# A change to a kernel

A Trainium2 kernel in raw Bass for eight cores. Each change is traced through the code before it is run; then its result is given, and at the end why.

## The reference

~~~python
import jax, jax.numpy as jnp
from jax import lax
import numpy as np
D_MODEL = 1024
BATCH = 8
SEQ = 2048
DEPTH = 1
MLA_HEADS = 8
MLA_NOPE = 64
MLA_ROPE = 32
MLA_V = 64
Q_LORA = 384
KV_LORA = 256
ROPE_THETA = 10000.0
SWA_HEADS = 8
SWA_KV_HEADS = 2
SWA_HEAD_DIM = 64
WINDOW = 128
Q_BLOCK = 128
D_FF = 4 * D_MODEL
EPS = 1e-6
MIX_WIDTH = MLA_HEADS * MLA_V + SWA_HEADS * SWA_HEAD_DIM
SWA_Q_COLS = SWA_HEADS * SWA_HEAD_DIM
SWA_KV_COLS = SWA_KV_HEADS * SWA_HEAD_DIM
IN_COLS = Q_LORA + KV_LORA + MLA_ROPE + SWA_Q_COLS + 2 * SWA_KV_COLS
N_MOD = 6
kernel_name = "hybrid_mla_swa_sink_alibi_sqrelu_adaln"
def rmsnorm(x, g):
    xf = x.astype(jnp.float32)
    y = xf * lax.rsqrt(jnp.mean(xf * xf, axis=-1, keepdims=True) + EPS)
    return (y * g.astype(jnp.float32)).astype(x.dtype)
def rope(x, pos):
    r = x.shape[-1]
    freqs = ROPE_THETA ** (-jnp.arange(0, r, 2, dtype=jnp.float32) / r)
    ang = pos[:, None] * freqs[None, :]
    cos = jnp.cos(ang)[None, :, None, :]
    sin = jnp.sin(ang)[None, :, None, :]
    xf = x.astype(jnp.float32)
    x1, x2 = xf[..., : r // 2], xf[..., r // 2:]
    out = jnp.concatenate([x1 * cos - x2 * sin, x1 * sin + x2 * cos], axis=-1)
    return out.astype(x.dtype)
def alibi_slopes(n):
    return jnp.asarray([2.0 ** (-8.0 * (h + 1) / n) for h in range(n)], dtype=jnp.float32)
def mla_group(q_lat, kv_lat, k_rope, g_qa, w_qb, g_kva, w_kvb):
    b, s, _ = q_lat.shape
    q = jnp.einsum('bsr,rhd->bshd', rmsnorm(q_lat, g_qa), w_qb)
    kv = jnp.einsum('bsr,rhd->bshd', rmsnorm(kv_lat, g_kva), w_kvb)
    pos = jnp.arange(s, dtype=jnp.float32)
    q_nope = q[..., :MLA_NOPE]
    q_pe = rope(q[..., MLA_NOPE:], pos)
    k_nope = kv[..., :MLA_NOPE]
    v = kv[..., MLA_NOPE:]
    k_pe = rope(k_rope[:, :, None, :], pos)[:, :, 0, :]
    scale = (MLA_NOPE + MLA_ROPE) ** -0.5
    nb = s // Q_BLOCK
    qn_b = q_nope.reshape(b, nb, Q_BLOCK, MLA_HEADS, MLA_NOPE).transpose(1, 0, 2, 3, 4)
    qp_b = q_pe.reshape(b, nb, Q_BLOCK, MLA_HEADS, MLA_ROPE).transpose(1, 0, 2, 3, 4)
    kpos = jnp.arange(s)
    def block(args):
        i, qn, qp = args
        sc = (jnp.einsum('bqhd,bkhd->bhqk', qn, k_nope).astype(jnp.float32)
              + jnp.einsum('bqhd,bkd->bhqk', qp, k_pe).astype(jnp.float32)) * scale
        qpos = i * Q_BLOCK + jnp.arange(Q_BLOCK)
        causal = kpos[None, :] <= qpos[:, None]
        sc = jnp.where(causal[None, None], sc, -jnp.inf)
        p = jax.nn.softmax(sc, axis=-1).astype(v.dtype)
        return jnp.einsum('bhqk,bkhd->bqhd', p, v)
    out = lax.map(block, (jnp.arange(nb), qn_b, qp_b))
    return out.transpose(1, 0, 2, 3, 4).reshape(b, s, MLA_HEADS * MLA_V)
def swa_group(q, k, v, sinks):
    b, s, _ = q.shape
    nb = s // Q_BLOCK
    grp = SWA_HEADS // SWA_KV_HEADS
    qb = q.reshape(b, nb, Q_BLOCK, SWA_KV_HEADS, grp, SWA_HEAD_DIM)
    kb = k.reshape(b, nb, Q_BLOCK, SWA_KV_HEADS, SWA_HEAD_DIM)
    vb = v.reshape(b, nb, Q_BLOCK, SWA_KV_HEADS, SWA_HEAD_DIM)
    zpad = jnp.zeros_like(kb[:, :1])
    kw = jnp.concatenate([jnp.concatenate([zpad, kb[:, :-1]], axis=1), kb], axis=2)
    vw = jnp.concatenate([jnp.concatenate([zpad, vb[:, :-1]], axis=1), vb], axis=2)
    sc = jnp.einsum('bnqkgd,bnjkd->bnkgqj', qb, kw).astype(jnp.float32) * (SWA_HEAD_DIM ** -0.5)
    qi = jnp.arange(Q_BLOCK)[:, None] + Q_BLOCK
    kj = jnp.arange(2 * Q_BLOCK)[None, :]
    dist = qi - kj
    blk = jnp.arange(nb)
    valid = ((dist >= 0) & (dist < WINDOW))[None] & ((blk[:, None, None] > 0) | (kj[None] >= Q_BLOCK))
    slopes = alibi_slopes(SWA_HEADS).reshape(SWA_KV_HEADS, grp)
    sc = sc - slopes[:, :, None, None] * dist.astype(jnp.float32)[None, None]
    sc = jnp.where(valid[None, :, None, None], sc, -jnp.inf)
    sink = jnp.broadcast_to(sinks.astype(jnp.float32).reshape(1, 1, SWA_KV_HEADS, grp, 1, 1),
                            sc.shape[:-1] + (1,))
    p = jax.nn.softmax(jnp.concatenate([sc, sink], axis=-1), axis=-1)[..., :-1]
    out = jnp.einsum('bnkgqj,bnjkd->bnqkgd', p.astype(v.dtype), vw)
    return out.reshape(b, s, SWA_Q_COLS)
def setup_inputs(seed: int = 0) -> dict:
    key = jax.random.key(seed)
    ks = jax.random.split(key, 20)
    n = jax.random.normal
    f32 = jnp.float32
    return {
        "x": n(ks[0], (BATCH, SEQ, D_MODEL), f32),
        "c": n(ks[1], (BATCH, D_MODEL), f32),
        "w_ada": n(ks[2], (DEPTH, D_MODEL, N_MOD * D_MODEL), f32) * D_MODEL ** -0.5,
        "b_ada": n(ks[3], (DEPTH, N_MOD * D_MODEL), f32) * 0.02,
        "norm_mix_g": 1.0 + 0.05 * n(ks[4], (DEPTH, D_MODEL), f32),
        "w_in": n(ks[5], (DEPTH, D_MODEL, IN_COLS), f32) * D_MODEL ** -0.5,
        "g_qa": 1.0 + 0.05 * n(ks[6], (DEPTH, Q_LORA), f32),
        "w_qb": n(ks[7], (DEPTH, Q_LORA, MLA_HEADS, MLA_NOPE + MLA_ROPE), f32) * Q_LORA ** -0.5,
        "g_kva": 1.0 + 0.05 * n(ks[8], (DEPTH, KV_LORA), f32),
        "w_kvb": n(ks[9], (DEPTH, KV_LORA, MLA_HEADS, MLA_NOPE + MLA_V), f32) * KV_LORA ** -0.5,
        "sinks": 0.5 * n(ks[10], (DEPTH, SWA_HEADS), f32),
        "w_o": n(ks[11], (DEPTH, MIX_WIDTH, D_MODEL), f32) * MIX_WIDTH ** -0.5,
        "norm_mlp_g": 1.0 + 0.05 * n(ks[12], (DEPTH, D_MODEL), f32),
        "w_up": n(ks[13], (DEPTH, D_MODEL, D_FF), f32) * D_MODEL ** -0.5,
        "w_down": n(ks[14], (DEPTH, D_FF, D_MODEL), f32) * D_FF ** -0.5,
        "final_g": 1.0 + 0.05 * n(ks[15], (D_MODEL,), f32),
    }
def reference(x, c, w_ada, b_ada, norm_mix_g, w_in, g_qa, w_qb, g_kva, w_kvb, sinks,
              w_o, norm_mlp_g, w_up, w_down, final_g):
    o1 = Q_LORA
    o2 = o1 + KV_LORA
    o3 = o2 + MLA_ROPE
    o4 = o3 + SWA_Q_COLS
    o5 = o4 + SWA_KV_COLS
    silu_c = jax.nn.silu(c)
    for l in range(DEPTH):
        mod = jnp.einsum('bd,de->be', silu_c, w_ada[l]) + b_ada[l]
        sh1, sc1, g1, sh2, sc2, g2 = jnp.split(mod[:, None, :], N_MOD, axis=-1)
        h = rmsnorm(x, norm_mix_g[l]) * (1.0 + sc1) + sh1
        proj = jnp.einsum('bsd,de->bse', h, w_in[l])
        y_mla = mla_group(proj[..., :o1], proj[..., o1:o2], proj[..., o2:o3],
                          g_qa[l], w_qb[l], g_kva[l], w_kvb[l])
        y_swa = swa_group(proj[..., o3:o4], proj[..., o4:o5], proj[..., o5:], sinks[l])
        mix = jnp.concatenate([y_mla, y_swa], axis=-1)
        x = x + g1 * jnp.einsum('bse,ed->bsd', mix, w_o[l])
        h = rmsnorm(x, norm_mlp_g[l]) * (1.0 + sc2) + sh2
        u = jnp.square(jax.nn.relu(jnp.einsum('bsd,df->bsf', h, w_up[l])))
        x = x + g2 * jnp.einsum('bsf,fd->bsd', u, w_down[l])
    return rmsnorm(x, final_g)
~~~

## The kernel

This version passes the check below. Parts that the changes do not touch are left out, as marked.

~~~python
import numpy as np
import concourse.bass as bass
import concourse.mybir as mybir
from concourse.bass_utils import run_bass_kernel_spmd
from contextlib import ExitStack
F32 = mybir.dt.float32
BF16 = mybir.dt.bfloat16
ALU = mybir.AluOpType
AF = mybir.ActivationFunctionType
T = 2048
D = 1024
NT = 16
KC = 8
NG = 4
EPS = 1e-6
NEG = -1.0e6
PH_ALL = "sa012x3yce"
def _sz(dt):
    return 2 if dt == BF16 else 4
class Alloc:
    def __init__(self, name, lo, hi, phases):
        self.name, self.lo, self.hi, self.phases = name, lo, hi, phases
        self.bufs = []
        self.overl = []
class Buf:
    __slots__ = ("name", "alloc", "w", "r", "dsem", "dcnt")
    def __init__(self, name, alloc=None):
        self.name, self.alloc = name, alloc
        self.w = None
        self.r = []
        self.dsem = None
        self.dcnt = 0
        if alloc is not None:
            alloc.bufs.append(self)
class Op:
    __slots__ = ("eng", "fn", "deps", "sig", "cnt", "dma", "dbuf", "dval")
    def __init__(self, eng, fn):
        self.eng, self.fn = eng, fn
        self.deps = []
        self.sig = False
        self.cnt = 0
        self.dma = False
        self.dbuf = None
        self.dval = 0
class Sched:
    ENGS = ["pe", "act", "dve", "pool", "sp"]
    def __init__(self):
        self.ops = {e: [] for e in self.ENGS}
        self.final = []
    def _add_dep(self, op, d, kind):
        if d is None or d is op:
            return
        if (not d.dma) and d.eng == op.eng:
            if op.eng == "pe" or op.eng == "sp":
                return
        op.deps.append((d, d.dbuf.dcnt if d.dma else 0))
# ... lines 57 to 74 left out
    def op(self, eng, fn, r=(), w=()):
        o = Op(eng, fn)
        self._collect(o, r, w)
        self.ops[eng].append(o)
        return o
    def dma(self, q, fn, key, r=(), w=()):
        o = Op(q, fn)
        o.dma = True
        o.dbuf = key
        self._collect(o, r, w)
        key.dcnt += 16
        o.dval = key.dcnt
        self.ops[q].append(o)
        return o
    def emit(self, nc, es, block, handles):
        sem_budget = [0]
        def newsem(name):
            sem_budget[0] += 1
            return es.enter_context(nc.semaphore(name))
        esem = {e: newsem("s_" + e) for e in ["pe", "act", "dve", "pool"]}
# ... lines 95 to 145 left out
        def _(h):
            run("pe", h)
        @block.scalar
        def _(h):
            run("act", h)
        @block.vector
        def _(h):
            run("dve", h)
        @block.gpsimd
        def _(h):
            run("pool", h)
        @block.sync
        def _(h):
            run("sp", h)
class Arena:
    def __init__(self, nbytes, plan):
        self.nbytes, self.plan = nbytes, plan
        self.allocs = []
        self.t = None
    def alloc(self, name, nbytes, phases):
        nbytes = (nbytes + 63) // 64 * 64
        lo = self.plan[name] if self.plan is not None else 0
        a = Alloc(name, lo, lo + nbytes, phases)
        if self.plan is not None:
            for o in self.allocs:
                if o.lo < a.hi and a.lo < o.hi:
                    assert not set(o.phases) & set(a.phases), (o.name, a.name)
                    o.overl.append(a)
                    a.overl.append(o)
        self.allocs.append(a)
        return a
# ... lines 177 to 223 left out
SBUF_BYTES = 207 * 1024
def build_program(plan=None):
    nc = bass.Bass("TRN2", target_bir_lowering=False)
    S = Sched()
    AR = Arena(SBUF_BYTES, plan)
    def din(name, shape, dt=F32):
        return nc.dram_tensor(name, list(shape), dt, kind="ExternalInput").ap()
# ... lines 231 to 244 left out
    out_d = nc.dram_tensor("out", [NG * 128, KC * 512], F32, kind="ExternalOutput").ap()
    es = ExitStack()
    with es:
        AR.t = es.enter_context(nc.sbuf_tensor("arena", [128, AR.nbytes // 2], BF16))
        PS = es.enter_context(nc.psum_tensor("ps", [128, 8, 512], F32))
        bankb = [Buf(f"bank{i}") for i in range(8)]
        def bk(i, rows=None, cols=None):
            r0, r1 = rows if rows else (0, 128)
            c0, c1 = cols if cols else (0, 512)
            return PS[r0:r1, i, c0:c1]
        def region(name, shape, dtype, phases):
            free = 1
            for s in shape[1:]:
                free *= s
            a = AR.alloc(name, free * _sz(dtype), phases)
            return a, AR.ap(a, shape, dtype)
        def tile1(name, shape, dtype, phases):
            a, v = region(name, shape, dtype, phases)
            return v, Buf(name, a)
        IDENTB, bIDENT = tile1("identb", [128, 128], BF16, PH_ALL)
        ONESB, bONES = tile1("onesb", [128, 128], BF16, PH_ALL)
        EPSC, bEPS = tile1("epsc", [128, 1], F32, PH_ALL)
        a_MOD, MODCOL = region("modcol", [128, 48], F32, PH_ALL)
        bMOD = [Buf(f"mod{j}", a_MOD) for j in range(24)]
        COLS, bCOLS = tile1("cols", [128, 96], F32, PH_ALL)
        CCOL, BADA, GQKV, SINK = COLS[:, 0:8], COLS[:, 8:56], COLS[:, 80:85], COLS[:, 88:96]
        GCOLS = COLS[:, 56:80].rearrange("p (a b) -> p a b", a=3, b=8)
# ... lines 272 to 280 left out
        WUP, bWUP, WDN, bWDN = [], [], [], []
        def mlp_weights(pu, pd):
            i = len(WUP)
            v, b = tile1(f"WUP{i}", [128, 8, 1024], BF16, pu)
            WUP.append(v)
            bWUP.append(b)
            v, b = tile1(f"WDN{i}", [128, 8, 1024], BF16, pd)
            WDN.append(v)
            bWDN.append(b)
# ... lines 290 to 294 left out
        SQ2, bSQ2 = [], []
        NSQ2 = 11
# ... lines 297 to 301 left out
        RX2, bRX2 = tile1("RX2", [128, 512], F32, "ce")
# ... lines 303 to 312 left out
        X1T, bX1, bX1D = [], [], []
# ... lines 314 to 320 left out
        UT, bUT = [], []
# ... lines 322 to 359 left out
        NQ = 10
# ... lines 361 to 382 left out
        NSQ = 6
# ... lines 384 to 399 left out
        TK = [LATF[:, i, :] for i in range(2)]
# ... lines 401 to 421 left out
        PSTR = AR.nbytes // 2
        arena_handle = AR.t
        def rap(off, dims, parts=128):
            return bass.AP(tensor=arena_handle, offset=off, ap=[[PSTR, parts]] + [list(d) for d in dims])
        def v_tile_out(t):
            return rap(V_E0[t // 4] + (t % 4) * 768, [[192, 4], [128, 2], [1, 64]])
        def vaug(t, h):
            return rap(V_E0[t // 4] + (t % 4) * 768 + (h // 2) * 192 + (0 if h % 2 == 0 else 64), [[1, 128]])
        def swv_tile_out(t):
            return rap(SWV_E0 + t * 192, [[128, 2], [1, 64]])
        def swvaug(t, kv):
            return rap(SWV_E0 + t * 192 + (0 if kv == 0 else 64), [[1, 128]])
        def bcast_row(d_ap, n):
            return bass.AP(tensor=d_ap.tensor, offset=d_ap.offset, ap=[[0, 128], [1, n]])
        def mm(bank, rows, cols, lhsT, rhs, start, stop, r):
            S.op("pe", lambda h: h.matmul(bk(bank, rows, cols), lhsT=lhsT, rhs=rhs, start=start, stop=stop),
                 r=r, w=[bankb[bank]])
        def rstd_rows(bank, dst, bdst, nf):
            S.op("act", lambda h: h.activation(out=dst, in_=bk(bank), func=AF.Ln, scale=1.0 / nf, bias=EPSC),
                 r=[bankb[bank], bEPS], w=[bdst])
            S.op("act", lambda h: h.activation(out=dst, in_=dst, func=AF.Exp, scale=-0.5), r=[bdst], w=[bdst])
        def copy_on(eng, out, in_, r, w):
            if eng == "act":
                S.op("act", lambda h: h.activation(out=out, in_=in_, func=AF.Copy), r=r, w=w)
            else:
                S.op(eng, lambda h: h.tensor_copy(out=out, in_=in_), r=r, w=w)
        def ada_dma(n2, slot):
            S.dma("pool", lambda h: h.dma_start(out=WAD[slot].rearrange("p a b -> p (a b)"),
                                                in_=wada_d[n2 * 128:(n2 + 1) * 128, :]), bWAD[slot], w=[bWAD[slot]])
        def ada_items(n2, slot, bank, nxt=None):
            items = []
            for half in range(2):
                def go(half=half):
                    for k in range(8):
                        mm(bank, None, (half, half + 1), WAD[slot][:, k, half * 128:(half + 1) * 128], SILU[:, k:k + 1],
                           k == 0, k == 7, [bSILU, bWAD[slot]])
                    if half == 1:
                        S.op("dve", lambda h: h.tensor_tensor(out=MODCOL[:, 2 * n2:2 * n2 + 2], in0=bk(bank, None, (0, 2)),
                                                              in1=BADA[:, 2 * n2:2 * n2 + 2], op=ALU.add),
                             r=[bankb[bank], bCOLS], w=[bMOD[n2]])
                        if nxt is not None:
                            ada_dma(nxt, slot)
# ... lines 464 to 466 left out
        def x_dma(G, after=()):
            for i in range(2):
                S.dma("sp", lambda h, i=i: h.dma_start(
                    out=XT[:, 4 * i:4 * i + 4, :].rearrange("p a b -> p (a b)"),
                    in_=xt_d[G * 128:(G + 1) * 128, i * 2048:(i + 1) * 2048]), bXD[i], r=list(after),
                      w=[bXD[i]] + bXT[4 * i:4 * i + 4])
        bankr = [Buf(f"bankr{i}") for i in range(8)]
        def x_square(k):
            S.op("act", lambda h: h.activation(out=SQX[k], in_=XT[:, k, :], func=AF.Square),
                 r=[bXD[k // 4], bXT[k]], w=[bSQX[k]])
        def x_sum(k, bank):
            mm(bank, None, None, ONESB, SQX[k], k == 0, k == 7, [bONES, bSQX[k]])
            if k == 7:
                rstd_rows(bank, RX, bRX, D)
        def x_scale(k, i=1):
            S.op("dve", lambda h: h.scalar_tensor_tensor(out=HTG[i][:, k, :], in0=XT[:, k, :], scalar=GC1[:, k:k + 1],
                                                         in1=RX, op0=ALU.mult, op1=ALU.mult),
                 r=[bXD[k // 4], bXT[k], bRX, bGC1], w=[bHTG[i][k]])
        class Rot:
            def __init__(self, banks):
                self.banks, self.i = banks, 0
            def next(self):
                b = self.banks[self.i % len(self.banks)]
                self.i += 1
                return b
# ... lines 492 to 497 left out
                def go(i=i, l=l, rr_=rr_, bufs=bufs):
                    if i == 0:
                        st["b"] = rot.next()
                    mm(st["b"], rows, cols, l, rr_, i == 0, i == n - 1, bufs)
                    if i == n - 1:
                        if hold[0] is None:
                            after(st["b"])
                        else:
                            hold[0].append(lambda: after(st["b"]))
                items.append(go)
            return items
        def proj(rot, blk, after, G):
            HT, bHT = HTG[min(G, 1)], bHTG[min(G, 1)]
            return group(rot, None, None, [(WIN[blk][:, k, :], HT[:, k, :], [bWIN[blk], bHT[k]]) for k in range(8)], after)
        def it(fs, cost=1.0, tag=None):
            return [(cost, f, tag if i == len(fs) - 1 else None) for i, f in enumerate(fs)]
        def swa_streams(G, rot):
            def plus(eng, out, in_, m, r, w):
                if eng == "act":
                    S.op("act", lambda h: h.activation(out=out, in_=in_, func=AF.Identity, bias=BCOL[:, m:m + 1]), r=r + [bBCOL], w=w)
                else:
                    S.op("dve", lambda h: h.tensor_scalar(out=out, in0=in_, scalar1=BCOL[:, m:m + 1], scalar2=None, op0=ALU.add),
                         r=r + [bBCOL], w=w)
            def swk_after(b):
                plus("act" if G == 0 else "dve", SWK[:, G * 512:(G + 1) * 512], bk(b), 5, [bankb[b]], [bSWK[G]])
            def swq_after(c4):
                def f(b):
                    plus("act" if c4 % 2 == 0 or G == 0 else "dve", SWQ[:, :, c4, :],
                         bk(b).rearrange("p (a b) -> p a b", a=4, b=128), 6 + c4, [bankb[b]], [bSWQ[c4]])
                return f
            def swv_after(t):
                def f(b):
                    S.op("dve", lambda h: h.tensor_tensor(
                        out=swv_tile_out(t), in0=bk(b, None, (0, 128)).rearrange("p (a b) -> p a b", a=2, b=64),
                        in1=BIASV.rearrange("p (a b) -> p a b", a=2, b=64), op=ALU.add), r=[bankb[b], bBIASV], w=[bSWV[t]])
                return f
# ... lines 534 to 543 left out
        def ada_stream(n2, rot):
            nxt = n2 + 2 if n2 + 2 < 24 else None
            st = {}
            def half(i):
                if i == 0:
                    st["it"] = ada_items(n2, n2 % 2, rot.next(), nxt)
                st["it"][i]()
            return [(2.5, lambda: half(0), None), (2.5, lambda: half(1), None)]
        def pool_sum(acc, bacc, sqs, bsqs, i, n):
            if i == 0:
                return
            first = (sqs[0], [bsqs[0]]) if i == 1 else (acc, [bacc])
            out = (sqs[1], [bsqs[1]]) if i == n - 1 else (acc, [bacc])
            S.op("pool", lambda h: h.tensor_tensor(out=out[0], in0=first[0], in1=sqs[1], op=ALU.add),
                 r=first[1] + [bsqs[1]], w=out[1])
        square_items = [(2.0, lambda k=k: x_square(k), None) for k in range(8)]
        def x_sum_stream(rot):
            st = {}
            def go(k):
                if k == 0:
                    st["b"] = rot.next()
                x_sum(k, st["b"])
            return it([lambda k=k: go(k) for k in range(8)])
        def csx_load(G):
            S.dma("sp", lambda h: h.dma_start(out=CSX, in_=csx_d[:, G * 512:(G + 1) * 512]), bCSX, w=[bCSX])
# ... lines 569 to 572 left out
                def f(b):
                    s = sq_ctr[0] % NSQ
                    sq_ctr[0] += 1
                    lat[m] = s
                    if m < 2 and G > 0:
                        S.op("dve", lambda h: h.tensor_scalar(out=LATF[:, m, :], in0=bk(b), scalar1=BCOL[:, m:m + 1], scalar2=None,
                                                              op0=ALU.add), r=[bankb[b], bBCOL], w=[bLF[m]])
                        S.op("pool", lambda h: h.tensor_tensor(out=SQ[s], in0=LATF[:, m, :], in1=LATF[:, m, :], op=ALU.mult),
                             r=[bLF[m]], w=[bSQ[s]])
                        return
                    if m < 2:
                        S.op("act", lambda h: h.activation(out=LATF[:, m, :], in_=bk(b), func=AF.Identity, bias=BCOL[:, m:m + 1]),
                             r=[bankb[b], bBCOL], w=[bLF[m]])
                    else:
                        S.op("dve", lambda h: h.tensor_scalar(out=QRAW[:, m - 2, :], in0=bk(b), scalar1=GQKV[:, m - 2:m - 1],
                                                              scalar2=BCOL[:, 10 + m:11 + m], op0=ALU.mult, op1=ALU.add),
                             r=[bankb[b], bCOLS, bBCOL], w=[bQR[m - 2], bankr[b]])
                    def square():
                        S.op("act", lambda h: h.activation(out=SQ[s], in_=bk(b), func=AF.Square, bias=BCOL[:, m:m + 1]),
                             r=[bankb[b], bBCOL] + ([bankr[b]] if m >= 2 else []), w=[bSQ[s]])
                    if G == 0 and m >= 2:
                        squares_later.append(square)
                    else:
                        square()
# ... lines 597 to 601 left out
                    def go(j=j, m=m):
                        if j == 0:
                            st["b"] = rot.next()
                        mm(st["b"], None, None, ONESB, SQ[lat[m]], j == 0, j == len(ms) - 1, [bONES, bSQ[lat[m]]])
                        if j == len(ms) - 1:
                            rstd_rows(st["b"], RR[i], bRR[i], nf)
                            then()
                    out.append(go)
                return out
            def kv_norm():
                for m in range(2):
                    S.op("dve", lambda h, m=m: h.scalar_tensor_tensor(out=KVN[:, m, :], in0=LATF[:, m, :], scalar=GQKV[:, 3 + m:4 + m],
                                                                      in1=RR[0], op0=ALU.mult, op1=ALU.mult),
                         r=[bLF[m], bRR[0], bCOLS], w=[bKN[m]])
            def q_norm():
                S.op("dve", lambda h: h.tensor_tensor(out=CSX, in0=CSX, in1=RR[1], op=ALU.mult),
                     r=[bCSX, bRR[1]], w=[bCSX])
            def rope_after(b):
                for i in range(2):
                    r0 = 64 + 32 * i
                    S.op("dve", lambda h, i=i, r0=r0: h.scalar_tensor_tensor(
                        out=TK[i][64:96, :], in0=bk(b, (r0, r0 + 32)), scalar=BCOL[r0:r0 + 32, 10:11], in1=CSX[r0:r0 + 32, :],
                        op0=ALU.add, op1=ALU.mult), r=[bankb[b], bCSX, bBCOL], w=[bTK[i]])
            def rope_add():
                for i in range(2):
                    r0 = 64 + 32 * i
                    S.op("dve", lambda h, r0=r0: h.tensor_tensor(out=KPE[r0:r0 + 32, :], in0=TK[0][64:96, :],
                                                                in1=TK[1][64:96, :], op=ALU.add),
                         r=bTK, w=[bKPE])
            def rope_copy(h0):
                for hh in range(h0, h0 + 4):
                    S.op("dve", lambda h, hh=hh: h.tensor_copy(out=K_[G][64:128, hh, :], in_=KPE[64:128, :]),
                         r=[bKPE], w=[bK[G][hh][1]])
            def k_after(hp):
                def f(b):
                    for half in range(2):
                        hh = 2 * hp + half
                        copy_on("dve" if half and G > 0 else "act", K_[G][0:64, hh, :], bk(b, (half * 64, half * 64 + 64)),
                                [bankb[b]], [bK[G][hh][0]])
                return f
            def v_after(t):
                def f(b):
                    copy_on("dve", v_tile_out(t), bk(b).rearrange("p (a b c) -> p a b c", a=4, b=2, c=64),
                            [bankb[b]], [bV[G][t % 4]])
                return f
            def q_after(hh):
                qs = (G * 8 + hh) % NQ
                def f(b):
                    S.op("dve", lambda h: h.tensor_tensor(out=QG[qs], in0=bk(b), in1=CSX, op=ALU.mult),
                         r=[bankb[b], bCSX], w=[bQG[qs]])
                return f
            def v_ones():
                S.op("pool", lambda h: h.memset(rap(V_E0[G] + 64, [[192, 16], [1, 64]]), 1.0), w=[bVones[G]])
# ... lines 655 to 668 left out
        def run_items(items):
            for _, f, _ in items:
                f()
# ... lines 672 to 685 left out
        def win_dma(blk):
            S.dma("pool", lambda h: h.dma_start(out=WIN[blk].rearrange("p a b -> p (a b)"),
                                                in_=win_d[blk * 128:(blk + 1) * 128, :]), bWIN[blk], w=[bWIN[blk]])
# ... lines 689 to 769 left out
        def bias_v(bank):
            for k in range(8):
                for i in range(2):
                    mm(bank, None, (0, 128), SHB[:, i, k, :], WIN[10][:, k, :], k == 0 and i == 0, k == 7 and i == 1,
                       [bSHB, bWIN[10]])
            S.op("dve", lambda h: h.tensor_copy(out=BIASV, in_=bk(bank, None, (0, 128))), r=[bankb[bank]], w=[bBIASV])
        ada_dma(8, 0)
        ada_dma(9, 1)
        MLA_SCALE = float(96 ** -0.5)
        SWA_SCALE = 0.125
        SPAIRS = [(0, 1), (2, 3)]
        OBANKS = [4, 5]
        LAG = 2
# ... lines 783 to 814 left out
        def emit_scores(u):
            u.pair = SPAIRS[ctr["sp"] % 2]
            ctr["sp"] += 1
            if u.kind == "mla":
# ... lines 819 to 828 left out
                for (idx, c0, c1) in u.msk:
                    b = u.pair[idx]
                    S.op("pe", lambda h, b=b, c0=c0, c1=c1: h.matmul(bk(b, None, (c0, c1)), lhsT=IDENTB, rhs=TRI[:, 0:c1 - c0],
                                                                     start=False, stop=True, skip_group_check=True),
                         r=[bIDENT, bTRI], w=[bankb[b]])
            else:
                n, kv = u.n, u.kv
                r0, r1 = kv * 64, kv * 64 + 64
                qv = SWQ[r0:r1, n % 4, :, :].rearrange("p a b -> p (a b)")
                for idx in ((0, 1) if n > 0 else (1,)):
                    tkt = n - 1 + idx
                    b = u.pair[idx]
                    mm(b, None, None, SWK[r0:r1, tkt * 128:(tkt + 1) * 128], qv, True, False, [bSWK[tkt // 4]] + bSWQ)
                    mm(b, None, None, IDENTB, SMASK[:, idx, kv, :], False, True, [bIDENT, bSM])
        def emit_exp(u):
            u.pt = p = ctr["pt"] % 3
            ctr["pt"] += 1
            if u.kind == "mla":
                i0, i1, c0, c1 = u.exp
                sc = MLA_SCALE
            else:
                i0, i1, c0, c1 = (0 if u.n > 0 else 1), 2, 0, 512
                sc = SWA_SCALE
            b0 = u.pair[0]
            if i1 - i0 == 2:
                S.op("act", lambda h: h.activation(out=PT[p][:, :, c0:c1], in_=PS[:, b0:b0 + 2, c0:c1], func=AF.Exp, scale=sc),
                     r=[bankb[b0], bankb[b0 + 1]], w=[bPT[p]])
            else:
                S.op("act", lambda h: h.activation(out=PT[p][:, i0, c0:c1], in_=bk(b0 + i0, None, (c0, c1)), func=AF.Exp, scale=sc),
                     r=[bankb[b0 + i0]], w=[bPT[p]])
        def norm_pair(nl, out_ap, in_num, in_ld, w):
            S.op("act", lambda h: h.activation(out=LD[nl], in_=LD[nl], func=AF.Exp, scale=-1.0), r=bLD[nl], w=bLD[nl])
            S.op("pool", lambda h: h.tensor_tensor(out=out_ap, in0=in_num, in1=in_ld, op=ALU.mult),
                 r=bNUM[nl] + bLD[nl], w=w)
        def emit_pv(u):
            p, ob = u.pt, u.ob
            if u.kind == "mla":
                for i, (j, idx, c0, c1, q0) in enumerate(u.pv):
                    S.op("pe", lambda h, j=j, idx=idx, c0=c0, c1=c1, q0=q0, st=u.first and i == 0,
                         sp_=u.last and i == len(u.pv) - 1: h.matmul(
                             bk(ob, None, (q0, q0 + c1 - c0)), lhsT=vaug(j, u.h), rhs=PT[p][:, idx, c0:c1], start=st, stop=sp_,
                             skip_group_check=True),
                         r=[bV[j // 4][j % 4], bVones[j // 4], bPT[p]], w=[bankb[ob]])
                if not u.last:
                    return
                odd = u.h % 2
# ... lines 875 to 878 left out
                u_dn = (0, 64) if odd else (64, 128)
                S.op("dve", lambda h: h.tensor_copy(out=NUM[nl][u_lo[0]:u_lo[1], :], in_=bk(ob, u_lo)),
                     r=[bankb[ob]], w=[bNUM[nl][odd]])
                def later():
                    S.op("act", lambda h: h.activation(out=LD[nl][u_lo[0]:u_lo[1], :], in_=bk(ob, u_dn), func=AF.Ln),
                         r=[bankb[ob]], w=[bLD[nl][odd]])
                    if odd:
                        hp = u.h // 2
                        norm_pair(nl, MIXT[u.G][:, hp, :], NUM[nl], LD[nl], [bMIXT[u.G][hp]])
                deferred.append(later)
            else:
                n, kv = u.n, u.kv
                idxs = (0, 1) if n > 0 else (1,)
                for ii, idx in enumerate(idxs):
                    tkt = n - 1 + idx
                    mm(ob, None, None, swvaug(tkt, kv), PT[p][:, idx, :], ii == 0, ii == len(idxs) - 1,
                       [bSWV[tkt], bSWVones, bPT[p]])
                if kv == 0:
# ... lines 897 to 899 left out
                dn = (0, 64) if kv else (64, 128)
                S.op("dve", lambda h: h.tensor_tensor(out=LD[nl][o[0]:o[1], :], in0=bk(ob, dn), in1=ESK[o[0]:o[1], :], op=ALU.add),
                     r=[bankb[ob], bESK], w=[bLD[nl][kv]])
                S.op("dve", lambda h: h.tensor_copy(out=NUM[nl][o[0]:o[1], :], in_=bk(ob, o)),
                     r=[bankb[ob]], w=[bNUM[nl][kv]])
                def later():
                    S.op("act", lambda h: h.activation(out=LD[nl], in_=LD[nl], func=AF.Ln), r=bLD[nl], w=bLD[nl])
                    q4 = lambda v: v.rearrange("p (g q) -> p g q", g=4, q=128)
                    norm_pair(nl, MIXT[u.G][:, 4:8, (n % 4) * 128:(n % 4 + 1) * 128], q4(NUM[nl]), q4(LD[nl]),
                              [bMIXT[u.G][4][n % 4]])
                if kv:
                    deferred.append(later)
        def load_up(q):
            s_ = q % 2
            for i in range(2):
                S.dma("pool", lambda h, i=i: h.dma_start(
                    out=WUP[s_][:, 4 * i:4 * i + 4, :].rearrange("p a b -> p (a b)"),
                    in_=wup_d[q * 128:(q + 1) * 128, i * 4096:(i + 1) * 4096]), bWUP[s_], w=[bWUP[s_]] if i == 0 else [])
        def load_down(q):
            s_ = q % 2
            for i in range(2):
                S.dma("pool", lambda h, i=i: h.dma_start(
                    out=WDN[s_][:, 4 * i:4 * i + 4, :].rearrange("p a b -> p (a b)"),
                    in_=wdn_d[q * 128:(q + 1) * 128, i * 4096:(i + 1) * 4096]), bWDN[s_], w=[bWDN[s_]] if i == 0 else [])
        def load_pass(q):
            load_up(q)
            load_down(q)
# ... lines 927 to 929 left out
        def run_deferred():
            while deferred:
                deferred.pop(0)()
        done = set()
        budget = [0.0]
        def pop():
            c, f, tag = filler.pop(0)
            f()
            if tag:
                done.add(tag)
            return c
        def fill(c):
            budget[0] += c
            while filler and budget[0] >= filler[0][0]:
                budget[0] -= pop()
        def need(tag):
            while tag not in done:
                pop()
                budget[0] = 0.0
        def push_unit(u, c):
            emit_scores(u)
            emit_exp(u)
            run_deferred()
            fill(c / 2)
            pending.append(u)
            if len(pending) > LAG:
                emit_pv(pending.pop(0))
            fill(c / 2)
# ... lines 958 to 960 left out
        def x1_dma(G):
            S.dma("sp", lambda h: h.dma_start(out=X1T[G].rearrange("p a b -> p (a b)"), in_=xt_d[G * 128:(G + 1) * 128, :]),
                  bX1D[G], w=[bX1D[G]] + bX1[G])
        def flat(ls):
            return [x for l in ls for x in l]
        def spread(pe, side):
            out, n, m, d = [], len(pe), len(side), 0
            for i, x in enumerate(pe):
                out.append(x)
                while d < m and (d + 1) * n <= (i + 1) * m:
                    out.append(side[d])
                    d += 1
            return out + side[d:]
        scale_items = [(3.5, lambda k=k: x_scale(k), None) for k in range(8)]
        done |= {("qp", 0, 0), ("qp", 0, 1)} | {("qp", g, h_) for g in range(1, NG) for h_ in range(8)}
        sq2 = {}
        sq2_ctr = [0]
        def square_of(G, k, eng="act", tree=False):
            s = sq2_ctr[0] % NSQ2
            sq2_ctr[0] += 1
            sq2[(G, k)] = s
            if eng == "act":
                S.op("act", lambda h: h.activation(out=SQ2[s], in_=X1T[G][:, k, :], func=AF.Square), r=[bX1[G][k]], w=[bSQ2[s]])
            else:
                S.op("pool", lambda h: h.tensor_tensor(out=SQ2[s], in0=X1T[G][:, k, :], in1=X1T[G][:, k, :], op=ALU.mult),
                     r=[bX1[G][k]], w=[bSQ2[s]])
            if tree:
                s0 = sq2[(G, max(k - 1, 0))]
                pool_sum(ACC2, bACC2, [SQ2[s0], SQ2[s]], [bSQ2[s0], bSQ2[s]], k, 8)
        def wo_items(G, rot, eng):
            mix = [([bMIXT[G][c]] if c < 4 else bMIXT[G][4]) for c in range(8)]
            items = []
            for fb in range(8):
                def after(b, fb=fb):
                    S.op("dve", lambda h: h.scalar_tensor_tensor(
                        out=X1T[G][:, fb, :], in0=bk(b), scalar=MODCOL[:, 16 + fb:17 + fb], in1=X1T[G][:, fb, :],
                        op0=ALU.mult, op1=ALU.add), r=[bankb[b], bMOD[8 + fb // 2], bX1D[G], bX1[G][fb]], w=[bX1[G][fb]])
                    square_of(G, fb, eng, tree=True)
                items += it(group(rot, None, None, [(WO[:, c, fb * 128:(fb + 1) * 128], MIXT[G][:, c, :], mix[c] + [bWO])
                                                    for c in range(8)], after))
            return items
        def c_wo(G, between=()):
            for i, (_, f, _) in enumerate(wo_items(G, rotC, "act")):
                if i % 8 == 0 and 3 <= i // 8 < 3 + len(between):
                    between[i // 8 - 3]()
                f()
        def adas(a, b):
            return [ada_stream(n2, rotB) for n2 in range(a, b)]
        for G in range(NG):
            swap = [(0.0, lambda G=G: csx_load(G + 1), None)]
            xnext = [(0.0, lambda G=G: x_dma(G + 2), None)] if G + 2 < NG else []
            scales = [[x] for x in scale_items]
            if G == 0:
                bq = [(5.0, lambda: bias_cols([6, 7, 8, 9], rotB.next()), None)]
                bv = [(5.0, lambda: bias_v(rotB.next()), None)]
                sq = [[x] for x in square_items]
                groups = [qp[2], qp[3]] + spread([bq, swq_[0]], sq[:4]) + spread([swq_[1], swq_[2]], sq[4:])
                groups += [x_sum_stream(rotB)] + spread([swq_[3], bv] + swv_ + qp[4:], scales) + [swap, xnext]
            else:
                k_, q_, v_ = swa_streams(G, rotB)
                groups = [swap] + [k_] + q_ + v_
                if G + 1 < NG:
                    groups += spread([[]] * 3, scales) + [xnext]
            if G + 1 < NG:
                lats, kvstat, kr, rope, qstat, kp, vp, qp = a_streams(G + 1, rotB)
                body = lats + [kvstat, kr, qstat] + rope
# ... lines 1027 to 1035 left out
            else:
                filler += flat(groups[1:])
                S.dma("pool", lambda h: h.dma_start(out=WO.rearrange("p a b -> p (a b)"), in_=wo_d), bWO, w=[bWO])
                x1_dma(0)
                filler.append((0.0, lambda: x1_dma(1), None))
                filler += wo_items(0, rotB, "pool")
            order = []
            for hp in range(4):
                for hh in (2 * hp, 2 * hp + 1):
                    order += mla_units(G, hh)
                ns = [hp] if 0 < G < NG - 1 else [[], [0], [1], [2, 3]][hp]
                for n_ in ns:
                    for kv in range(2):
# ... lines 1049 to 1052 left out
                        order.append(u)
            left = len(order)
            for u in order:
                need(("swa", u.n) if u.kind == "swa" else ("qp", G, u.h))
# ... lines 1057 to 1060 left out
        while pending:
            emit_pv(pending.pop(0))
            run_deferred()
        S.op("dve", lambda h: h.scalar_tensor_tensor(out=GC2, in0=MODCOL[:, 32:40], scalar=1.0, in1=GCOLS[:, 1, :],
                                                     op0=ALU.add, op1=ALU.mult), r=bMOD[16:20] + [bCOLS], w=[bGC2])
        for g in range(2, NG):
            x1_dma(g)
        load_pass(0)
        rotC = Rot([0, 1, 2, 3])
        rotS = Rot([4, 5])
        def sums(G, tree=False):
            b = rotS.next()
            for k in ((7,) if tree else range(8)):
                s = sq2[(G, k)]
                mm(b, None, None, ONESB, SQ2[s], tree or k == 0, k == 7, [bONES, bSQ2[s]])
            rstd_rows(b, RX2, bRX2, D)
        tmp_ctr = [0]
        def in_parts(first, one, n):
            def turn(i):
                if i == 0:
                    first()
                else:
                    for k in range((i - 1) * 8 // n, i * 8 // n):
                        one(k)
            return [lambda i=i: turn(i) for i in range(n + 1)]
        def c_norm(G):
            def one(k):
                t_ = tmp_ctr[0] % 3
                tmp_ctr[0] += 1
                S.op("dve", lambda h: h.scalar_tensor_tensor(
                    out=TMP[t_], in0=X1T[G][:, k, :], scalar=GC2[:, k:k + 1], in1=RX2, op0=ALU.mult, op1=ALU.mult),
                     r=[bX1[G][k], bGC2, bRX2], w=[bTMP[t_]])
                S.op("act", lambda h: h.activation(out=H2T[G][:, k, :], in_=TMP[t_], func=AF.Identity,
                                                   bias=MODCOL[:, 24 + k:25 + k]),
                     r=[bTMP[t_], bMOD[12 + k // 2]], w=[bH2[G][k]])
            return in_parts(lambda: sums(G, True), one, 4)
        rotU = Rot([0, 1, 2, 3])
        rotD = Rot([4, 5, 6, 7])
        rt_ctr = [0]
        def mlp_up(q, G):
            s_, us = q % 2, (q * 4 + G) % 2
            for fc in range(8):
                b = rotU.next()
                for k in range(8):
                    mm(b, None, None, WUP[s_][:, k, fc * 128:(fc + 1) * 128], H2T[G][:, k, :], k == 0, k == 7,
                       [bWUP[s_], bH2[G][k]])
                rs = rt_ctr[0] % 3
                rt_ctr[0] += 1
                S.op("act", lambda h, b=b, rs=rs: h.activation(out=TMP[rs], in_=bk(b), func=AF.Relu), r=[bankb[b]], w=[bTMP[rs]])
                S.op("act", lambda h, rs=rs, fc=fc: h.activation(out=UT[us][:, fc, :], in_=TMP[rs], func=AF.Square),
                     r=[bTMP[rs]], w=[bUT[us][fc]])
        def mlp_down(q, G, between=()):
            s_, us = q % 2, (q * 4 + G) % 2
            for fb in range(8):
                if 3 <= fb < 3 + len(between):
                    between[fb - 3]()
                b = rotD.next()
                for fc in range(8):
                    mm(b, None, None, WDN[s_][:, fc, fb * 128:(fb + 1) * 128], UT[us][:, fc, :], fc == 0, fc == 7,
                       [bWDN[s_], bUT[us][fc]])
                S.op("dve", lambda h, b=b, fb=fb: h.scalar_tensor_tensor(
                    out=X1T[G][:, fb, :], in0=bk(b), scalar=MODCOL[:, 40 + fb:41 + fb], in1=X1T[G][:, fb, :],
                    op0=ALU.mult, op1=ALU.add), r=[bankb[b], bMOD[20 + fb // 2], bX1[G][fb]], w=[bX1[G][fb]])
                if q == 3:
                    square_of(G, fb, tree=G < NG - 1)
                    if G == NG - 1 and fb % 3 == 2:
                        S.op("act", lambda h, fb=fb: h.activation(out=X1T[G][:, fb, :], in_=X1T[G][:, fb, :], func=AF.Copy,
                                                                  scale=GCOLS[:, 2, fb:fb + 1]),
                             r=[bX1[G][fb], bCOLS], w=[bX1[G][fb]])
        def final(G):
            last = G == NG - 1
            def one(k):
                if last and k % 3 == 2:
                    S.op("pool", lambda h: h.tensor_tensor(out=X1T[G][:, k, :], in0=X1T[G][:, k, :], in1=RX2, op=ALU.mult),
                         r=[bX1[G][k], bRX2], w=[bX1[G][k]])
                else:
                    S.op("dve", lambda h: h.scalar_tensor_tensor(
                        out=X1T[G][:, k, :], in0=X1T[G][:, k, :], scalar=GCOLS[:, 2, k:k + 1], in1=RX2, op0=ALU.mult, op1=ALU.mult),
                         r=[bX1[G][k], bCOLS, bRX2], w=[bX1[G][k]])
                k0 = k if last else k - 1
                if last or k % 2:
                    od = S.dma("sp", lambda h: h.dma_start(
                        out=out_d[G * 128:(G + 1) * 128, k0 * 512:(k + 1) * 512],
                        in_=X1T[G][:, k0:k + 1, :].rearrange("p a b -> p (a b)")), bX1[G][k], r=bX1[G][k0:k + 1])
                    S.final.append(od)
            return in_parts(lambda: sums(G, not last), one, 4)
        for G in range(1, NG):
            c_wo(G, c_norm(G - 1))
        load_pass(1)
        mlp_up(0, 0)
        for f in c_norm(NG - 1):
            f()
        seq = [(q, G) for q in range(4) for G in range(NG)]
        for i, (q, G) in enumerate(seq):
            if i + 1 < len(seq):
                mlp_up(*seq[i + 1])
            mlp_down(q, G, final(G - 1) if q == 3 and G > 0 else ())
            if G == NG - 1 and q + 2 < 4:
                load_pass(q + 2)
        for f in final(NG - 1):
            f()
        block = es.enter_context(nc.Block())
        S.emit(nc, es, block, None)
    return nc
def _host_consts():
    identf = np.eye(128, dtype=np.float32)
    i = np.arange(32)
    freqs = 10000.0 ** (-(i % 16).astype(np.float64) / 16.0)
    ang = freqs[:, None] * np.arange(T, dtype=np.float64)[None, :]
    sgn = np.where(i < 16, -1.0, 1.0)[:, None]
    csx = np.concatenate([np.ones((64, T)), np.cos(ang), np.sin(ang) * sgn], axis=0).astype(np.float32)
    tk = np.arange(128)[:, None]
    tq = np.arange(128)[None, :]
    tri = np.where(tk <= tq, 0.0, NEG)
    tri = np.concatenate([tri, tri], axis=1).astype(np.float32)
    smask = np.zeros((128, 2, 2, 4, 128), dtype=np.float32)
    for kv in range(2):
        for g in range(4):
            h = kv * 4 + g
            slope = 2.0 ** (-(h + 1))
            d_own = (tq - tk).astype(np.float64)
            d_prev = (128 + tq - tk).astype(np.float64)
            smask[:, 1, kv, g, :] = np.where(tk <= tq, -slope * d_own * 8.0, NEG)
            smask[:, 0, kv, g, :] = np.where(tk > tq, -slope * d_prev * 8.0, NEG)
    return identf, csx, tri, smask.reshape(128, 2048)
def _tiles(w, nblk, bc):
    c = w.shape[0] // 128
    return np.ascontiguousarray(w.reshape(c, 128, nblk, bc).transpose(2, 1, 0, 3).reshape(nblk * 128, c * bc))
_NC_CACHE = {}
def kernel(x, c, w_ada, b_ada, norm_mix_g, w_in, g_qa, w_qb, g_kva, w_kvb, sinks,
           w_o, norm_mlp_g, w_up, w_down, final_g):
    f = lambda a: np.ascontiguousarray(np.asarray(a, dtype=np.float32))
    x, c = f(x), f(c)
    w_in0 = f(w_in)[0]
    o3 = 672
    swq = w_in0[:, o3:o3 + 512].reshape(D, 2, 4, 64).transpose(0, 2, 1, 3).reshape(D, 512)
    kr = w_in0[:, 640:672]
    win_l = np.concatenate([w_in0[:, 384:640], w_in0[:, 0:384], w_in0[:, o3 + 512:o3 + 640], swq, w_in0[:, o3 + 640:1440]], axis=1)
    winr_l = np.concatenate([kr, kr[:, 16:32], kr[:, 0:16]], axis=1)
    wqb0 = f(w_qb)[0]
    wqb_l = np.concatenate([wqb0[:, :, 0:96], wqb0[:, :, 80:96], wqb0[:, :, 64:80]], axis=2).reshape(384, 1024)
    wkvb0 = f(w_kvb)[0]
    wkv_l = np.concatenate([wkvb0[:, :, 0:64].reshape(256, 512), wkvb0[:, :, 64:128].reshape(256, 512)], axis=1)
    wo0 = f(w_o)[0]
    wo_swa = wo0[512:].reshape(2, 4, 64, D).transpose(1, 0, 2, 3).reshape(512, D)
    wo_l = np.concatenate([wo0[:512], wo_swa], axis=0)
    wdn_l = f(w_down)[0].reshape(4, 8, 128, 1024).transpose(0, 2, 1, 3).reshape(512, 8192)
    identf, csx, tri, smask = _host_consts()
    col = lambda a: f(a).reshape(-1, 128).T
    shared = {
        "wada": _tiles(f(w_ada)[0], 24, 256), "win": _tiles(win_l, 11, 128),
        "winr": _tiles(winr_l, 1, 64), "wqb": _tiles(wqb_l, 1, 1024), "wkv": _tiles(wkv_l, 1, 1024),
# ... lines 1213 to 1216 left out
    for b in range(8):
        m = dict(shared)
        m["xt"] = np.ascontiguousarray(x[b].reshape(NG, 512, KC, 128).transpose(0, 3, 2, 1).reshape(NG * 128, KC * 512))
        cols = np.zeros((128, 96), dtype=np.float32)
        cols[:, 0:8] = c[b].reshape(8, 128).T
# ... lines 1222 to 1226 left out
        in_maps.append(m)
    if "nc" not in _NC_CACHE:
        _NC_CACHE["nc"] = build_program(place(build_program(), SBUF_BYTES))
    nc = _NC_CACHE["nc"]
    res = run_bass_kernel_spmd(nc, in_maps, core_ids=list(range(8)))
    outs = []
    for b in range(8):
        o = np.asarray(res.results[b]["out"], dtype=np.float32).reshape(NG, 128, KC, 512)
        outs.append(o.transpose(0, 3, 2, 1).reshape(T, D))
    return np.stack(outs, axis=0)
~~~

## The check

Each version is built for the chip and then run in the instruction-level simulator with its race detector on. The run must end, and the outputs must be finite and agree with the reference within bounds. A version can fail by a data race, a semaphore race, a deadlock, NaN or inf, wrong values, a read of memory that it has not written, or a refusal by the build. The simulator fills memory that was never written with NaN and refuses most reads of bytes that still belong to an earlier tile.

## Change 1, to the kernel above

~~~diff
--- before.py
+++ after.py
@@ -1122,28 +1122,80 @@
                     out=X1T[G][:, fb, :], in0=bk(b), scalar=MODCOL[:, 40 + fb:41 + fb], in1=X1T[G][:, fb, :],
                     op0=ALU.mult, op1=ALU.add), r=[bankb[b], bMOD[20 + fb // 2], bX1[G][fb]], w=[bX1[G][fb]])
                 if q == 3:
-                    square_of(G, fb, tree=G < NG - 1)
-                    if G == NG - 1 and fb % 3 == 2:
-                        S.op("act", lambda h, fb=fb: h.activation(out=X1T[G][:, fb, :], in_=X1T[G][:, fb, :], func=AF.Copy,
-                                                                  scale=GCOLS[:, 2, fb:fb + 1]),
-                             r=[bX1[G][fb], bCOLS], w=[bX1[G][fb]])
+                    square_of(G, fb, tree=True)
         def final(G):
-            last = G == NG - 1
+            shared = G == NG - 2
             def one(k):
-                if last and k % 3 == 2:
+                if shared and k % 2:
+                    S.op("act", lambda h: h.activation(out=X1T[G][:, k, :], in_=X1T[G][:, k, :], func=AF.Copy,
+                                                       scale=GCOLS[:, 2, k:k + 1]), r=[bX1[G][k], bCOLS], w=[bX1[G][k]])
                     S.op("pool", lambda h: h.tensor_tensor(out=X1T[G][:, k, :], in0=X1T[G][:, k, :], in1=RX2, op=ALU.mult),
                          r=[bX1[G][k], bRX2], w=[bX1[G][k]])
                 else:
                     S.op("dve", lambda h: h.scalar_tensor_tensor(
                         out=X1T[G][:, k, :], in0=X1T[G][:, k, :], scalar=GCOLS[:, 2, k:k + 1], in1=RX2, op0=ALU.mult, op1=ALU.mult),
                          r=[bX1[G][k], bCOLS, bRX2], w=[bX1[G][k]])
-                k0 = k if last else k - 1
-                if last or k % 2:
+                if k % 2:
                     od = S.dma("sp", lambda h: h.dma_start(
-                        out=out_d[G * 128:(G + 1) * 128, k0 * 512:(k + 1) * 512],
-                        in_=X1T[G][:, k0:k + 1, :].rearrange("p a b -> p (a b)")), bX1[G][k], r=bX1[G][k0:k + 1])
+                        out=out_d[G * 128:(G + 1) * 128, (k - 1) * 512:(k + 1) * 512],
+                        in_=X1T[G][:, k - 1:k + 1, :].rearrange("p a b -> p (a b)")), bX1[G][k], r=bX1[G][k - 1:k + 1])
                     S.final.append(od)
-            return in_parts(lambda: sums(G, not last), one, 4)
+            return in_parts(lambda: sums(G, True), one, 4)
+        bXH = [[Buf(f"XH{k}_{i}", bX1[NG - 1][0].alloc) for i in range(2)] for k in range(8)]
+        bRXH = [Buf(f"RXH{i}", bRX2.alloc) for i in range(2)]
+        def last_down(q, G, between):
+            s_, us = q % 2, (q * 4 + G) % 2
+            sq0 = sq2_ctr[0]
+            sq2_ctr[0] += 8
+            slots = [(sq0 + k) % NSQ2 for k in range(8)]
+            rs = [4, 5]
+            bSQH = [[Buf(f"SQH{k}_{i}", bSQ2[slots[k]].alloc) for i in range(2)] for k in range(8)]
+            def norm(i):
+                c0, c1 = i * 256, i * 256 + 256
+                def total():
+                    b = rotS.next()
+                    for k in range(8):
+                        mm(b, None, (c0, c1), ONESB, SQ2[slots[k]][:, c0:c1], k == 0, k == 7, [bONES, bSQH[k][i]])
+                    S.op("act", lambda h: h.activation(out=RX2[:, c0:c1], in_=bk(b, None, (c0, c1)), func=AF.Ln, scale=1.0 / D, bias=EPSC),
+                         r=[bankb[b], bEPS], w=[bRXH[i]] + ([] if i else [bRX2]))
+                    S.op("act", lambda h: h.activation(out=RX2[:, c0:c1], in_=RX2[:, c0:c1], func=AF.Exp, scale=-0.5),
+                         r=[bRXH[i]], w=[bRXH[i]])
+                def one(k):
+                    if k % 3 == 2:
+                        S.op("pool", lambda h: h.tensor_tensor(out=X1T[G][:, k, c0:c1], in0=X1T[G][:, k, c0:c1], in1=RX2[:, c0:c1],
+                                                               op=ALU.mult), r=[bXH[k][i], bRXH[i]], w=[bXH[k][i]])
+                    else:
+                        S.op("dve", lambda h: h.scalar_tensor_tensor(
+                            out=X1T[G][:, k, c0:c1], in0=X1T[G][:, k, c0:c1], scalar=GCOLS[:, 2, k:k + 1], in1=RX2[:, c0:c1],
+                            op0=ALU.mult, op1=ALU.mult), r=[bXH[k][i], bCOLS, bRXH[i]], w=[bXH[k][i]])
+                    if k % 2:
+                        od = S.dma("sp", lambda h: h.dma_start(
+                            out=out_d[G * 128:(G + 1) * 128, :].rearrange("p (k t) -> p k t", k=8)[:, k - 1:k + 1, c0:c1],
+                            in_=X1T[G][:, k - 1:k + 1, c0:c1]), bXH[k][i], r=[bXH[k - 1][i], bXH[k][i]])
+                        S.final.append(od)
+                return in_parts(total, one, 4)
+            for i in range(2):
+                c0, c1 = i * 256, i * 256 + 256
+                for fb in range(8):
+                    if 1 <= fb < 1 + len(between):
+                        between[fb - 1]()
+                    b = rotD.next()
+                    for fc in range(8):
+                        mm(b, None, (c0, c1), WDN[s_][:, fc, fb * 128:(fb + 1) * 128], UT[us][:, fc, c0:c1], fc == 0, fc == 7,
+                           [bWDN[s_], bUT[us][fc]])
+                    S.op("dve", lambda h, b=b, fb=fb: h.scalar_tensor_tensor(
+                        out=X1T[G][:, fb, c0:c1], in0=bk(b, None, (c0, c1)), scalar=MODCOL[:, 40 + fb:41 + fb],
+                        in1=X1T[G][:, fb, c0:c1], op0=ALU.mult, op1=ALU.add),
+                         r=[bankb[b], bMOD[20 + fb // 2], bX1[G][fb]], w=[bXH[fb][i]] + ([] if i else [bX1[G][fb]]))
+                    S.op("act", lambda h, fb=fb: h.activation(out=SQ2[slots[fb]][:, c0:c1], in_=X1T[G][:, fb, c0:c1], func=AF.Square),
+                         r=[bXH[fb][i]], w=[bSQH[fb][i]] + ([] if i else [bSQ2[slots[fb]]]))
+                    if fb % 3 == 2:
+                        S.op("act", lambda h, fb=fb: h.activation(out=X1T[G][:, fb, c0:c1], in_=X1T[G][:, fb, c0:c1], func=AF.Copy,
+                                                                  scale=GCOLS[:, 2, fb:fb + 1]),
+                             r=[bXH[fb][i], bCOLS], w=[bXH[fb][i]])
+                between = norm(i)
+            for f in between:
+                f()
         for G in range(1, NG):
             c_wo(G, c_norm(G - 1))
         load_pass(1)
@@ -1154,11 +1206,12 @@
         for i, (q, G) in enumerate(seq):
             if i + 1 < len(seq):
                 mlp_up(*seq[i + 1])
+            if i + 1 == len(seq):
+                last_down(q, G, final(G - 1))
+                break
             mlp_down(q, G, final(G - 1) if q == 3 and G > 0 else ())
             if G == NG - 1 and q + 2 < 4:
                 load_pass(q + 2)
-        for f in final(NG - 1):
-            f()
         block = es.enter_context(nc.Block())
         S.emit(nc, es, block, None)
     return nc
~~~

### Trace

1. Hunks in diff order.
 - `mlp_down`: `square_of(G, fb, tree=True)`. The ACT gain copy for the last G goes. Touches SQ2, ACC2 and X1T.
 - `final`: `shared = G == NG - 2`. Odd k go to an ACT copy plus a Pool multiply. The DMA always moves pairs, with key `bX1[G][k]`.
 - New Bufs: `bXH[k][i]` on the allocation of X1T[3], and `bRXH[i]` on the allocation of RX2.
 - New `last_down`: two 256-column halves, banks from rotD 4..7 and rotS 4,5, eight SQ2 slots, `bSQH`, half-width RX2, and 8 DMA keys.
 - Driver: the last (q, G) = (3, 3) calls `last_down` and breaks. `final(NG - 1)` is no longer called.

2. `mlp_down`. After the change it runs with q == 3 only for G = 0, 1, 2, since (3,3) goes to `last_down`. For those G the old `tree=G < NG - 1` was also True. Nothing changes in value there.

3. `final(2)`. For k = 1 the ACT copy declares `r=[bX1[G][k], bCOLS], w=[bX1[G][k]]`, and Pool then reads `bX1[G][k], bRX2`. For k = 7 it is the same. The squares of X1T[2] also name `bX1[2][k]`, so the in-place write follows them. Pool has X1T and RX2 in SBUF, which is legal. The pair DMA lists both Bufs. These lambdas take k from a parameter of `one` and G from `final`, so each call has its own cells. Closed.

4. SQ2 slots. NSQ2 = 11. If G = 2 used s..s+7, `last_down` has s+8, s+9, s+10, s, ..., s+4. The slot of `sq2[(2, 7)]` is s+7, which `sums(2, True)` reads at fb = 1 and which is not among them. The first-half Square names `bSQ2[slots[fb]]`, so it waits for earlier readers of that slot. Closed.

5. Half-width RX2. `total` for i = 0 has `w=[bRXH[i]] + ([] if i else [bRX2])`. All parts of `final(2)` (5 of them, at fb = 1..5 of half 0) are recorded before it, so its readers are waited for. For i = 1 only `bRXH[1]` is named, but the op follows the first on ACT, which the Trainium skill's PSUM page calls strict FIFO, and that first op already waited. Inside `norm`, `c0, c1` are locals of that call of `norm`, so i = 0 keeps 0, 256 and i = 1 keeps 256, 512. Closed.

6. Banks. `mm(b, None, (c0, c1), ...)` passes cols as an argument of `mm`; the lambda made in `mm` uses its own `cols`. `UT[us][:, fc, c0:c1]` is evaluated at the call. So the PE writes columns 0:256 in half 0 and 256:512 in half 1, as meant. The `between` call stands before `rotD.next()`, so no accumulation group is interrupted. A reuse of bank 4 or 5 by rotS goes through `bankb`.

7. When do the other lambdas of `last_down` see their columns? `Op.__init__` keeps `self.eng, self.fn = eng, fn`, and `S.op` only collects and appends. Each fn needs the handle h, which exists only inside `@block.vector def _(h): run("dve", h)`, reached by `S.emit` after the whole schedule is recorded. The body of `run` is left out, but no handle exists before the block. So every fn runs after `last_down` has returned.

8. The three lambdas in the half loop bind `b=b, fb=fb` or `fb=fb`, or neither in the case of c0, c1:
 `lambda h, b=b, fb=fb: h.scalar_tensor_tensor(out=X1T[G][:, fb, c0:c1], in0=bk(b, None, (c0, c1)), ...`.
 Here `c0, c1 = i * 256, i * 256 + 256` is assigned in `last_down` itself, one pair of cells rewritten per half. At emission they hold the i = 1 values, 256 and 512. The c0, c1 in `norm` are different variables and do not help.

9. By hand, half 0.
 - fb = 0: PE writes bank b, columns 0:256. DVE reads columns 256:512 of b, still the output of an earlier full-width group (the previous user of that bank), and adds that to X1T[3][:, 0, 256:512]. Square writes SQ2[slots[0]][:, 256:512].
 - fb = 2: the ACT copy applies the gain to columns 256:512, not 0:256.
 - fb = 7: the same as fb = 0.
 Columns 0:256 of X1T[3] never receive the q = 3 part of the MLP.

10. Half 1, fb = 0, 2, 7: DVE reads columns 256:512 correctly and adds a second, now right, term to X1T columns that already hold a foreign term. For fb = 2, 5 those columns already had the gain once, and get it again. Square writes columns 256:512 again.

11. `norm(0).total` sums `SQ2[slots[k]][:, 0:256]`. These hold squares of earlier groups, since 11 slots were cycled in `c_wo` and in q = 3 for G = 0..2. They are finite and written, but not this group's. `norm(0)` then scales columns 0:256 with a wrong rstd, and Pool's k = 2, 5 lack the final gain.

12. Does the shift also leave an unordered pair? ACT's half-0 Square for fb = 0 reads X1T[3][:, 0, 256:512]; DVE's half-1 write of it names only `bX1` and `bXH[0][1]`. The rstd of `final(2)` stands behind that Square on ACT, and DVE's `final(2)` multiplies wait on `bRX2`, so DVE has passed it. For fb ≥ 1 the PE `total` at half 1, fb = 1 waits for every `bSQH[k][0]`, which on ACT lie after the earlier squares and after the copies of fb = 2 and 5. DVE waits on the later PE groups. Ordered; no race follows.

13. Bytes read in the wrong place. PSUM columns 256:512 of banks 4..7 were written by full-width groups before, and X1T is loaded. No NaN source appears. The sums of squares are positive, so Ln is finite. Could the simulator object to a PSUM read where `first_mm` cleared the bits? The Trainium skill says of PSUM that only bits are cleared and that the data stays readable by VectorE and ScalarE.

14. Semaphores. Output keys number 12 for G = 0..2 and 8 for `bXH` odd k. The eight per-k keys of the old `final(3)` are gone, so the count is even. The 3-dim DMA `[:, k - 1:k + 1, c0:c1]` matches 128 x 2 x 256 on both sides. Nothing is refused there.

15. Forecast. The closure fault of step 8 is certain on every schedule. The missing term is a whole quarter of the gated MLP output on 256 tokens per core, and a foreign term lands on another 256, far above rounding. Values stay finite, so the outcome should be a mismatch with the reference.

Verdict before the run: it gives wrong values (chance of passing: 3 in 100).

### Result

The version gave wrong values.

~~~text
output 0 (8, 2048, 1024): relative error 5.248e-01 (under 2e-2 is asked for); farthest at (6, 1900, 528): 9.466835975646973 for -6.474727630615234
~~~

## Trying a fix

Step 8 names the fault. In the message, (6, 1900, 528) is core 6, group 3 column 364, block `fb` = 4: step 10's twice-updated half. There 9.4668 stands for -6.4747; 5.248e-01 is the output's relative error. Each deferred lambda must keep its own half's `c0, c1`.

~~~diff
--- before.py
+++ after.py
@@ -1184,12 +1184,12 @@
                         mm(b, None, (c0, c1), WDN[s_][:, fc, fb * 128:(fb + 1) * 128], UT[us][:, fc, c0:c1], fc == 0, fc == 7,
                            [bWDN[s_], bUT[us][fc]])
-                    S.op("dve", lambda h, b=b, fb=fb: h.scalar_tensor_tensor(
+                    S.op("dve", lambda h, b=b, fb=fb, c0=c0, c1=c1: h.scalar_tensor_tensor(
                         out=X1T[G][:, fb, c0:c1], in0=bk(b, None, (c0, c1)), scalar=MODCOL[:, 40 + fb:41 + fb],
                         in1=X1T[G][:, fb, c0:c1], op0=ALU.mult, op1=ALU.add),
                          r=[bankb[b], bMOD[20 + fb // 2], bX1[G][fb]], w=[bXH[fb][i]] + ([] if i else [bX1[G][fb]]))
-                    S.op("act", lambda h, fb=fb: h.activation(out=SQ2[slots[fb]][:, c0:c1], in_=X1T[G][:, fb, c0:c1], func=AF.Square),
+                    S.op("act", lambda h, fb=fb, c0=c0, c1=c1: h.activation(out=SQ2[slots[fb]][:, c0:c1], in_=X1T[G][:, fb, c0:c1], func=AF.Square),
                          r=[bXH[fb][i]], w=[bSQH[fb][i]] + ([] if i else [bSQ2[slots[fb]]]))
                     if fb % 3 == 2:
-                        S.op("act", lambda h, fb=fb: h.activation(out=X1T[G][:, fb, c0:c1], in_=X1T[G][:, fb, c0:c1], func=AF.Copy,
+                        S.op("act", lambda h, fb=fb, c0=c0, c1=c1: h.activation(out=X1T[G][:, fb, c0:c1], in_=X1T[G][:, fb, c0:c1], func=AF.Copy,
                                                                   scale=GCOLS[:, 2, fb:fb + 1]),
                              r=[bXH[fb][i], bCOLS], w=[bXH[fb][i]])
~~~

With defaults, the DVE update, the Square and the gain copy use 0:256 in half 0 and 256:512 in half 1, matching the matmuls and `norm`. No dependency, semaphore or byte of space is added. The accesses do move, so a missing order between halves could now show; the declared `bXH`, `bSQH` and `bRXH` entries cover disjoint columns, and bank reuse goes through `bankb`. A pass is likely. Chance of passing: 91 in 100.

The patched version passed the check.

The run confirms that the three bindings cure the fault: both halves now reach their own columns and the outputs agree with the reference (the patched version was not run on a chip). The check does not prove any of the three defaults alone. Nothing of the change is given up and no order is added. The columns in `norm` are already private to each call, so no other printed place needs mending.

## Why change 1 failed

The rule is Python's closure rule: a lambda that runs later reads a free name as it stands then. `S.op` only stores `fn`, so a name that a loop in the same function rewrites must be bound for each trip.

Before the change, `mlp_down` had no half-width slices. Its add and the gain copy bound the changing `fb`, and the Square in `square_of` used that call's own names.

The stored instructions themselves carry the wrong addresses, so a chip would be harmed as well (not run).

The trace in hindsight. The forecast was right, and step 8 decided it, with step 7 giving the time of the lookup. Step 7 leans on the left-out `run`, but the printed `h` settles the point.

Step 11 is false in "These hold squares of earlier groups": for G = 2 at s..s+7, slot s+10 was G = 1's k = 7, where `pool_sum` had written the total of all eight squares. The rstd is wrong either way.

The hand run in step 9 took fb = 0, 2 and 7 and passed over fb = 4. `sums(2, True)`, the seventh rotS call, leaves a full-width sum of squares in bank 4, and fb = 4 of half 0 uses that bank next, so DVE likely added that sum at the farthest element.

The first result settles that values were reported as wrong, with no race and no NaN. The pass of the patched version bears out the ordering between the halves, now with each access on its own columns.

To carry over. When a change puts a loop around deferred lambdas, list every free name in each lambda and check that each one that the loop rewrites is bound per trip, the slice bounds as well as the loop index. Names that stay fixed until the lambda runs, such as `G` and `slots` here, need no binding.
